# A change to a kernel

A Trainium2 kernel in raw Bass. Each change is traced through the code before it is run; then its result is given, and at the end why.

## The inputs

From the reference program:

~~~python
D_MODEL = 2048
BATCH = 1
SEQ = 256
DEPTH = 1
D_CONV = D_MODEL // 2
CONV_GROUPS = 16
CONV_WIDTH = 3
D_ATTN = D_MODEL - D_CONV
N_HEADS = 8
HEAD_DIM = D_ATTN // N_HEADS
D_MIX = D_CONV + D_ATTN
D_IN = 4 * D_CONV + 4 * D_ATTN
MOBA_BLOCK = 256
MOBA_TOPK = 3
Q_CHUNK = 64
EPS = 1e-6
CTX_LEN = 256
GRID_W = 64
HEAD_DIM_2 = 64
N_Q_HEADS = D_MODEL // (2 * HEAD_DIM_2)
N_KV_HEADS = N_Q_HEADS // 4
ATTN_WIDTH = N_Q_HEADS * HEAD_DIM_2
KV_WIDTH = N_KV_HEADS * HEAD_DIM_2
POOL_WINDOWS = (2, 4, 8, 16)
POOL_GROUPS = len(POOL_WINDOWS)
POOL_WIDTH = D_MODEL - ATTN_WIDTH
POOL_GROUP_DIM = POOL_WIDTH // POOL_GROUPS
MIX_WIDTH = ATTN_WIDTH + POOL_WIDTH
IN_WIDTH = ATTN_WIDTH + 2 * KV_WIDTH + POOL_WIDTH
D_FF = 4 * D_MODEL
WINDOW = 128
BLOCK = 128
ROPE_BASE = 10000.0
N_MOD = 6
NEG_INF = -1e30
_drawn_inputs = setup_inputs
def setup_inputs(seed=0):
    out = dict(first_inputs(seed))
    for name, value in second_inputs(seed + 1).items():
        if name != "x":
            out[name + "_2"] = value
    return out
def setup_inputs(seed=0):
    import zlib
    import numpy as np
    out = dict(_drawn_inputs(seed))
    spreads = {}
    factors = {'ctx_2': 4.045,
     'norm_attn_w_2': 8.0,
     'norm_mlp_w_2': 7.36,
     'attn_sink_2': 8.0,
     'pool_scale_2': 3.065,
     'final_norm_w_2': 2.915}
    for name, (base, spread) in spreads.items():
        noise = np.random.default_rng([zlib.crc32(name.encode()), seed]).standard_normal(out[name].shape)
        drawn = base * np.exp(spread * noise) if base else spread * noise
        out[name] = __import__('jax').numpy.asarray(drawn.astype(out[name].dtype))
    for name, factor in factors.items():
        out[name] = (out[name] * factor).astype(out[name].dtype)
    return out
~~~

## The kernel

This version passes the check below. Parts that the changes do not touch are left out, as marked.

~~~python
from contextlib import ExitStack, contextmanager
import numpy as np
import concourse.bass as bass
from concourse import mybir
ALU = mybir.AluOpType
ACT = mybir.ActivationFunctionType
AX = mybir.AxisListType
F32 = mybir.dt.float32
F32R = mybir.dt.float32r
BF16 = mybir.dt.bfloat16
P = 128
T = 256
D = 2048
KT = D // P
HALF = KT // 2 * P
# ... lines 16 to 19 left out
CONV_TILES = 8
UNITS_IN, UNITS_OUT = 64, 16
UNITS_KV, UNITS_Q, UNITS_U = 8, 8, 8
MLP_GROUPS = 4
U_OUT1 = UNITS_IN
U_KV = U_OUT1 + UNITS_OUT
U_Q = U_KV + UNITS_KV
U_POOL = U_Q + UNITS_Q
U_OUT2 = U_POOL + UNITS_U
# ... lines 29 to 34 stand in the diff
VEC = {}
_at = 0
for _name, _n in (("gain1", 16), ("conv_w", 24), ("conv_gain", 8), ("attn_gain", 8), ("q_gain", 1), ("k_gain", 1),
                  ("norm_attn", 16), ("norm_mlp", 16), ("b_ada", 96), ("pool_scale", 8), ("final", 16),
                  ("c", 16), ("c_ctx", 16)):
    VEC[_name] = _at
    _at += _n
NVEC = _at
ADA_TILES = 96
# ... lines 44 to 46 left out
LAPS = {
    "act q": {"p_turned": 4, "p_copied": 4, "hi_done": 4, "values": 2, "nt_hi": 2, "tile": 2, "es_ready": 2, "probs_ready": 8},
    "act up": {"relu_done": 2, "nt_hi": 2, "hi_done": 4},
    "act down": {"hi_done": 4},
    "act last down": {"hi_done": 4, "sqs": 2, "sq_ready": 2},
    "dve w_out": {"nt_ready": 4, "lo_done": 8, "nt": 4, "inC": 4, "sqs": 4, "sq_added": 4},
    "dve q": {"p_turned": 4, "p_copied2": 4, "rot": 2, "seq": 14, "rope_done": 2, "qr_ready": 2, "nt": 2, "inB": 2, "scores": 8, "negmax_ready": 2, "lo_done": 4, "tile": 2, "probs_scaled": 8},
    "dve w_out_2": {"lo_done": 8, "sqs": 4, "sq_added": 4, "x_hi": 4, "inA": 4},
    "dve up": {"relu_done": 2, "seq": 2, "lo_done": 4, "nt": 2, "inB": 2},
    "dve down": {"seq": 2, "lo_done": 4},
    "dve gate down": {"seq": 4, "lo_done": 8, "gate_taken": 2},
    "dve last down": {"seq": 6, "lo_done": 4, "sqs": 2, "sq_added": 2},
}
class Turns:
    def __init__(self):
        self.base, self.i, self.per, self.local = {}, None, {}, {}
    def value(self, name, back=0):
        v = self.base.get(name, 0) + self.local.get(name, 0) - back
        if self.i is None or not self.per.get(name, 0):
# ... lines 66 to 85 left out
def program(nc, t_in, out):
    with ExitStack() as ctx:
        def sb(name, shape, dt=F32):
            return ctx.enter_context(nc.sbuf_tensor(name, shape, dt))
        def sem(name):
            return ctx.enter_context(nc.semaphore(name))
        resid = sb("resid", [P, KT, T])
        actA_all = sb("actA", [P, KT * WIDE], F32R)
        actA = actA_all[:, 0:KT * 2 * T].rearrange("p (k n) -> p k n", k=KT)
# ... lines 95 to 97 left out
        hi = sb("hi", [P, RING, HALF], F32R)
        lo = sb("lo", [P, RING, HALF], F32R)
        ada_raw = sb("ada_raw", [P, 2, 4, 512])
        vec = sb("vec", [P, NVEC])
# ... lines 102 to 105 left out
        ones = sb("ones", [P, P])
# ... lines 107 to 110 left out
        ss = sb("ss", [P, 12])
# ... lines 112 to 115 left out
        t4 = sb("t4", [P, 4, T])
        sq = sb("sq", [P, 2, T])
        sm = sb("sm", [P, 48])
        W = sb("W", [P, 4096])
# ... lines 120 to 135 left out
        y2 = W[:, 2048:2560].rearrange("p (s t) -> p s t", s=2)
        qr = W[:, 2560:2816]
        t2a, t2b = W[:, 2816:3072], W[:, 3072:3328]
        with nc.sbuf_tensor("x_tok", [P, 2, D], F32) as x_tok, nc.sbuf_tensor("ctx_tok", [P, 2, D], F32) as ctx_tok:
            xg = x_tok[:].rearrange("p a (k t) -> p (a k) t", t=T)
        xsq = W[:].rearrange("p (k t) -> p k t", t=T)
        with nc.sbuf_tensor("mix1", [P, 4, 8, T], F32) as mix1:
            pass
        y_attn, z_attn, y_conv, z_conv = (mix1[:, i] for i in range(4))
        with nc.sbuf_tensor("actC", [P, KT, 2 * T], F32R) as actC:
            pass
        with nc.sbuf_tensor("blk2", [P, 8192], F32) as blk2:
# ... lines 148 to 159 left out
        pool_w = ada_raw[:, 0].rearrange("p k n -> p (k n)").rearrange("p (g k n) -> p g k n", g=4, k=2)
        G = [ctx.enter_context(nc.psum_tensor(f"G{i}", [P, 512], F32)) for i in range(2)]
        ADA = ctx.enter_context(nc.psum_tensor("ADA", [P, 512], F32))
        M = ctx.enter_context(nc.psum_tensor("M", [P, 512], F32))
        S = [ctx.enter_context(nc.psum_tensor(f"S{i}", [P, 512], F32)) for i in range(4)]
        BC = M[:, 0:T]
        SUMS = S[1][:, 3 * P:3 * P + 4]
        ROT = M[:, T:2 * T]
        PART = S[0][:, 3 * P:3 * P + 4]
        CTX_BC = S[3][:, T:2 * T]
        ORDER = (0, 2, 1, 3)
        small_in = sem("small_in")
# ... lines 172 to 178 stand in the diff
        hi_done = sem("hi_done")
        lo_done = sem("lo_done")
        w_used = sem("w_used")
        evac_done = sem("evac_done")
        ada_used = sem("ada_used")
        ada_copied = sem("ada_copied")
        ada_taken, part_summed, part_added = sem("ada_taken"), sem("part_summed"), sem("part_added")
        ada_summed = sem("ada_summed")
        ada_added = sem("ada_added")
# ... lines 188 to 197 left out
        nt_ready = sem("nt_ready")
        nt_hi = sem("nt_hi")
        inA, inB, inC = sem("inA"), sem("inB"), sem("inC")
# ... lines 201 to 216 left out
        out_ready, out_sent = sem("out_ready"), sem("out_sent")
        dve_seq, act_seq = sem("dve_seq"), sem("act_seq")
        block = ctx.enter_context(nc.Block())
        @block.sync
        def _(sp):
            stream, ada_w = t_in["stream"], t_in["w_ada"]
            def place(n):
                unit, half = n // 2, n % 2
                if U_Q <= unit < U_OUT2:
# ... lines 226 to 235 stand in the diff
            sp.dma_start(vec[:], t_in["vec"]).then_inc(vec_in, 16)
            for b in range(4):
                sp.dma_start(resid[:, 4 * b:4 * b + 4, :], t_in["xT"][:, 4 * b:4 * b + 4, :]).then_inc(x_in[b], 16)
                if b == 0:
# ... lines 240 to 255 stand in the diff
                    ada_load(n, 0, ada_used, n)
                elif u == U_OUT1 - 2:
                    ada_load(4 * KT, 0, ada_used, 2 * KT)
                elif u == U_KV - 4:
                    ada_load(4 * KT + 1, 1, ada_taken, 2 * KT)
                weight(2 * u % RING, 2 * u + 8)
                weight((2 * u + 1) % RING, 2 * u + 9)
            e = 2
            for u in range(U_KV, U_OUT2):
# ... lines 265 to 267 left out
                weight(2 * u % RING, 2 * u + 8)
                weight((2 * u + 1) % RING, 2 * u + 9)
            def weights(first, last):
                with sp.Fori(0, 2 * (last - first) // RING) as i:
                    for j in range(RING):
                        weight(j, i * RING + 2 * first + 8 + j)
            def gate_load(k):
                m, g = divmod(k, 4)
                src = ada_w[5 * KT:6 * KT].rearrange("(n m) p (g c) -> m g p n c", m=4, g=4)[m, g]
                if k > 1:
                    sp.wait_ge(gate_taken, 1 * (k - 1))
                sp.dma_start(ada_raw[:, k % 2], src).then_inc(gate_full[k % 2], 16)
            weights(U_OUT2, U_MLP)
            sp.wait_ge(pool_ready, 4)
# ... lines 282 to 295 left out
            for i in range(4):
                sp.wait_ge(out_ready, i + 1)
                sp.dma_start(out[:, 4 * i:4 * i + 4, :], resid[:, 4 * i:4 * i + 4, :]).then_inc(out_sent, 16)
            sp.wait_ge(out_sent, 64)
        def one(i, add=0):
            return slice(i + add, i + add + 1) if isinstance(i, int) else bass.ds(i + add if add else i, 1)
        class At:
            def __init__(self, base, per=0, i=0):
                self.base, self.per, self.i = base, per, i
            def unit(self, j, add=0, times=1):
                v = (self.base + j) * times + add
                return v if isinstance(self.i, int) and not self.i else self.i * (self.per * times) + v
# ... lines 308 to 311 left out
        def _(pool):
            pool.memset(neg_half[:], -0.5).then_inc(const_ready, 1)
            pool.memset(ms[:], 1.0).then_inc(const_ready, 1)
            pool.memset(ss[:], 0.0).then_inc(const_ready, 1)
# ... lines 316 to 324 left out
            pool.memset(W[:, 2816:2818], 0.0).then_inc(pad_ready, 1)
# ... lines 326 to 328 left out
            for s in range(4):
                pool.dma_start(ctx_raw[:, s], t_in["ctxT"][:, s]).then_inc(ctx_full[s], 16)
            with pool.Fori(0, 3) as i:
                for s in range(4):
                    pool.wait_ge(inC, i * 4 + s + 1)
                    pool.dma_start(ctx_raw[:, s:s + 1], t_in["ctxT"][:, bass.ds(i * 4 + 4 + s, 1)]).then_inc(ctx_full[s], 16)
            power(13)
            pool.wait_ge(w_used, 2 * U_KV + 8)
            pool.dma_start(inv_count, t_in["inv_count"]).then_inc(blk2_in, 16)
            pool.dma_start(rope, t_in["rope"]).then_inc(blk2_in, 16)
            pool.dma_start(rot, t_in["rot"]).then_inc(blk2_in, 16)
            pool.dma_start(sinks, t_in["sinks"]).then_inc(blk2_in, 16)
            pool.memset(upad2, 0.0).then_inc(sink_ready, 1)
            pool.wait_ge(ada_used, 2 * KT + KT)
            pool.dma_start(pool_w, t_in["pool_w"]).then_inc(pool_in, 16)
            pool.wait_ge(w_used, 2 * U_OUT2 + 2)
# ... lines 345 to 349 left out
        def _(pe):
            turn = Turns()
            def half_unit(at, j, half, x, ready=None, ready_base=0, extra=0):
                slot = (2 * j + half) % RING
                pe.wait_ge(lo_done, at.unit(j, 1 + half, 2))
                if half == 0 and not (isinstance(at.i, int) and at.base + j < 2):
                    pe.wait_ge(evac_done, at.unit(j, -1))
                bank, wide = G[j % 2][:, 0:T], G[j % 2][:, 0:T + extra]
                for n in range(KT // 2):
                    k = half * KT // 2 + n
                    if ready is not None:
                        pe.wait_ge(ready, ready_base + k + 1)
                    cols = slice(n * P, (n + 1) * P)
                    pe.matmul(wide, hi[:, slot, cols], x[:, k, 0:T + extra], start=(k == 0), stop=False, skip_group_check=True)
                    pe.matmul(wide, lo[:, slot, cols], x[:, k, 0:T + extra], start=False, stop=False, skip_group_check=True)
                    m = pe.matmul(bank, hi[:, slot, cols], x[:, k, T + extra:2 * T + extra], start=False, stop=(k == KT - 1),
                                  skip_group_check=True)
                m.then_inc(w_used, 1)
            def unit(at, j, x, ready=None, ready_base=0, ada=None):
                half_unit(at, j, 0, x, ready, ready_base)
                if ada is not None:
                    if ada % KT == 0 and ada > 0:
                        ada_turn()
                    else:
                        ada_rows(ada)
                half_unit(at, j, 1, x, ready, ready_base)
                if ada is not None and ada % KT == 0 and ada > 0:
                    ada_rows(ada)
            def pair_unit(at, j, x, ready=None, ready_base=0):
                pe.wait_ge(lo_done, at.unit(j, 2, 2))
                pe.wait_ge(evac_done, at.unit(j, -1))
                bank = G[j % 2]
                for k in range(KT):
                    slot, n = (2 * j + k // 8) % RING, k % 8
                    if ready is not None:
                        pe.wait_ge(ready, ready_base + k + 1)
                    cols = slice(n * P, (n + 1) * P)
                    pe.matmul(bank[:], hi[:, slot, cols], x[:, k, :], start=(k == 0), stop=False, skip_group_check=True)
                    m = pe.matmul(bank[:, 0:T], lo[:, slot, cols], x[:, k, 0:T], start=False, stop=(k == KT - 1),
                                  skip_group_check=True)
                    if n == 7:
                        m.then_inc(w_used, 1)
            def ada_rows(n):
                block, k = divmod(n, KT)
                if n == 0:
                    pe.wait_ge(c_ready, 2)
                elif k == 0:
                    pe.wait_ge(ada_added, block)
                slot, load = (0, n + 1) if n < 2 * KT else (n % 2, 2 * KT + (n - 2 * KT) // 2 + 1)
                pe.wait_ge(ada_full[slot], 16 * load)
                for g in range(4):
                    m = pe.matmul(ADA[32 * g:32 * g + 32, :], cpad[:, 4 * (k % 4) + g, 6 - 2 * (k // 4):38 - 2 * (k // 4)], ada_raw[:, slot, g, :],
                                  start=(k == 0), stop=(k == KT - 1), tile_position=(0, 32 * g), skip_group_check=True)
                m.then_inc(ada_used, 1)
            def ada_turn():
                pe.wait_ge(ada_copied, turn.next("block"))
                for m in range(4):
                    x = pe.matmul(ADA[:, 8 * m:8 * m + 8], adas[:, m * P:(m + 1) * P], sel8[:], start=(m == 0), stop=(m == 3),
                                  skip_group_check=True)
                x.then_inc(ada_summed, 1)
            def part_sums(n):
# ... lines 411 to 413 left out
                for m in range(4):
                    x = pe.matmul(PART[:, m:m + 1], part[:, m * P:(m + 1) * P], ones[:, 0:1], start=(m == 0), stop=(m == 3),
                                  skip_group_check=True)
                x.then_inc(part_summed, 1)
            def token_sums(tiles, wait_sq=True):
# ... lines 419 to 421 left out
                if not (isinstance(n, int) and n == 0):
                    pe.wait_ge(sum_taken, n)
                for c, x in enumerate(tiles):
                    m = pe.matmul(SUMS[:, c:c + 1], x, ones[:, 0:1], start=(c == 0), stop=(c == len(tiles) - 1),
                                  skip_group_check=True)
                m.then_inc(sum_ready, 1)
            def broadcast(dst=BC):
                pe.wait_ge(diag_ready, turn.next("norm"))
                pe.matmul(dst, ones[:], diag, start=True, stop=True, skip_group_check=True).then_inc(bc_ready, 1)
            def head_scores():
                pe.wait_ge(qk_ready, turn.next("head"))
                pe.matmul(S[0][:, 0:P], qg[:, 0:P], kn[:, 0:P], start=True, stop=False, skip_group_check=True)
                pe.matmul(S[0][:, 0:P], maskb[:, 0], maskb[:, 1], start=False, stop=False, skip_group_check=True)
                pe.matmul(S[0][:, P:3 * P], qg[:, P:T], kn[:], start=False, stop=False, skip_group_check=True)
                pe.matmul(S[0][:, T:3 * P], maskb[:, 0], maskb[:, 1], start=False, stop=True,
                          skip_group_check=True).then_inc(scores_ready, 1)
# ... lines 438 to 442 left out
                    m = pe.transpose(S[1][:, n * P:(n + 1) * P], P1[:, n * P:(n + 1) * P], ident[:])
                m.then_inc(p_turned, 1)
            def head_values():
                pe.wait_ge(p_copied, turn.value("head"))
                pe.wait_ge(v_copied, turn.value("head"))
                pe.matmul(S[3][:, 0:T], Vt1[:, 0:P], PT1[:, 0:T], start=True, stop=False, skip_group_check=True)
                pe.matmul(S[3][:, P:T], Vt1[:, P:T], PT1[:, T:3 * P], start=False, stop=True,
                          skip_group_check=True).then_inc(head_ready, 1)
# ... lines 451 to 462 stand in the diff
                    broadcast(CTX_BC)
                if prev and h % 2 == 0:
                    part_sums(h // 2 - 1)
                unit(at, 2, actA, ada=2 * h + 1)
                if prev:
                    head_values()
                token_sums(ss0 + ss1)
                unit(at, 3, actA)
                broadcast()
                if prev:
                    token_sums(ss0)
            def conv_body(h):
                at, tail, last = At(4 * h), h == HEADS, h == HEADS + CONV_TILES - 1
                if tail:
                    half_unit(at, 0, 0, actA)
                    ada_turn()
                    half_unit(at, 0, 1, actA)
                    head_scores()
                else:
                    unit(at, 0, actA, ada=2 * h)
                if h == HEADS + 1:
                    token_sums(ss1)
                unit(at, 1, actA)
                if tail:
                    head_turn()
                    ada_rows(2 * h)
                if h == HEADS + 1:
                    broadcast()
                if h % 2 == 0:
                    part_sums(h // 2 - 1)
                unit(at, 2, actA, ada=2 * h + 1)
                if tail:
                    head_values()
                half_unit(at, 3, 0, actA)
                if last:
                    token_sums(ss1)
                half_unit(at, 3, 1, actA)
                if tail:
                    token_sums(ss0)
# ... lines 502 to 518 stand in the diff
            broadcast()
            def out_tiles(n, ks, ready=False):
                at, bank = At(U_OUT1), G[n % 2][:, 0:T]
                for k in ks:
                    if ready:
                        pe.wait_ge(inB, k + 1)
                    slot, cols = (2 * n + k // 8) % RING, slice(k % 8 * P, (k % 8 + 1) * P)
                    pe.matmul(bank, hi[:, slot, cols], actB[:, k, 0:T], start=(k == 0), stop=False, skip_group_check=True)
                    pe.matmul(bank, lo[:, slot, cols], actB[:, k, 0:T], start=False, stop=False, skip_group_check=True)
                    m = pe.matmul(bank, hi[:, slot, cols], actB[:, k, T:2 * T], start=False, stop=(k == KT - 1),
                                  skip_group_check=True)
                return m
            for n in range(2):
                pe.wait_ge(lo_done, 2 * (U_OUT1 + n) + 1)
                pe.wait_ge(evac_done, U_OUT1 + n - 1)
                m = out_tiles(n, range(8), n == 0)
                if n == 0:
                    m.then_inc(w_used, 1)
            for n in range(2):
                pe.wait_ge(lo_done, 2 * (U_OUT1 + n) + 2)
                out_tiles(n, range(8, KT - 1), n == 0)
            out_tiles(0, (KT - 1,), True).then_inc(w_used, 2)
            out_tiles(1, (KT - 1,)).then_inc(w_used, 1)
            for n in range(2, UNITS_OUT):
                unit(At(U_OUT1), n, actB)
# ... lines 544 to 554 left out
            def rotate(y, evacuated):
# ... lines 556 to 559 left out
                pe.matmul(ROT, rot, y, start=True, stop=True, skip_group_check=True).then_inc(rot_ready, 1)
# ... lines 561 to 585 left out
            def tile_scores(s):
                pe.wait_ge(qr_ready, turn.next("tile"))
                for t in range(2):
                    for h in range(2):
                        rows = slice(64 * h, 64 * h + 64)
                        bank = S[2 * h + t]
# ... lines 592 to 594 left out
                for t in range(2):
                    for h in range(2):
                        cols = slice(P, T) if t == 0 else slice(0, P)
                        pe.matmul(S[2 * h + t][:, cols], maskb[:, 0], maskb[:, 2 + t], start=False, stop=True,
                                  skip_group_check=True).then_inc(scores_ready, 1)
# ... lines 600 to 630 left out
            def tiles_of(n, ks, first=False, last=False):
                bank = G[n % 2][:, 0:T]
                for k in ks:
# ... lines 634 to 637 left out
                    slot, cols = 2 * n + k // 8, slice(k % 8 * P, (k % 8 + 1) * P)
                    pe.matmul(bank, hi[:, slot, cols], actB[:, k, 0:T], start=(first and k == ks[0]), stop=False, skip_group_check=True)
                    pe.matmul(bank, lo[:, slot, cols], actB[:, k, 0:T], start=False, stop=False, skip_group_check=True)
                    m = pe.matmul(bank, hi[:, slot, cols], actB[:, k, T:2 * T], start=False, stop=(last and k == ks[-1]),
                                  skip_group_check=True)
# ... lines 643 to 672 left out
            pe.wait_ge(lo_done, at.unit(0, 2, 2))
# ... lines 674 to 678 left out
            pe.wait_ge(lo_done, at.unit(1, 2, 2))
# ... lines 680 to 683 left out
            tiles_of(0, (7,)).then_inc(w_used, 1)
            tiles_of(1, (7,))
            tiles_of(0, (8, 9), last=True).then_inc(w_used, 2)
            tiles_of(1, (8, 9), last=True).then_inc(w_used, 1)
# ... lines 688 to 701 left out
            def gate_sums():
                pe.wait_ge(gate_taken, KT)
                for m in range(KT):
                    x = pe.matmul(S[0][:, m:m + 1], gate_part[:, m * P:(m + 1) * P], ones[:, 0:1], start=(m == 0), stop=(m == KT - 1),
                                  skip_group_check=True)
# ... lines 707 to 735 left out
        def _(act):
            turn = Turns()
            def own(event):
                act.wait_ge(event, turn.next(event.name))
            def copy(dst, src):
                return act.activation(dst, src, ACT.Copy)
            def split(at, j, half=1):
                slot = (2 * j + half) % RING
                act.wait_ge(raw_full[slot], at.loads(j, half) * 16)
                act.wait_ge(w_used, at.unit(j, 1 + half, 2))
                copy(hi[:, slot], raw[:, slot]).then_inc(hi_done, 1)
                own(hi_done)
            def evacuated(at, j):
                act.wait_ge(evac_done, at.unit(j, 1))
            def evacuate(at, j, dst, func=ACT.Copy):
                act.wait_ge(w_used, at.unit(j, 2, 2))
                if not (isinstance(at.i, int) and at.base + j < 1):
                    act.wait_ge(evac_done, at.unit(j))
                act.activation(dst, G[j % 2][:, 0:T], func).then_inc(evac_done, 1)
# ... lines 755 to 759 left out
            def high(dst, src):
                act.wait_ge(nt_ready, turn.next("nt"))
                copy(dst, src).then_inc(nt_hi, 1)
                own(nt_hi)
            def shifted_high(dst, src, shift):
                act.wait_ge(nt_ready, turn.next("nt"))
                act.activation(dst, src, ACT.Identity, bias=shift).then_inc(nt_hi, 1)
                own(nt_hi)
            def part_load(n, row):
                act.wait_ge(ada_taken, n)
                src = t_in["w_ada"][row] if isinstance(row, int) else t_in["w_ada"][bass.ds(row, 1)].rearrange("a p n -> (a p) n")
                act.dma_start(ada_raw[:, 1].rearrange("p k n -> p (k n)"), src).then_inc(ada_full[1], 16)
            def head_probs():
                act.wait_ge(negmax_ready, turn.next("head"))
                act.activation(P1[:, 0:P], S[0][:, 0:P], ACT.Exp, bias=sm[:, 2:3], scale=sm[:, 4:5], accum_out=sm[:, 6:7])
                act.activation(P1[:, P:3 * P], S[0][:, P:3 * P], ACT.Exp, bias=sm[:, 3:4], scale=sm[:, 5:6],
                               accum_out=sm[:, 7:8]).then_inc(probs_ready, 1)
# ... lines 777 to 784 left out
            def sums_used():
                n = turn.value("sum")
                if not (isinstance(n, int) and n == 0):
                    act.wait_ge(sum_ready, n)
                turn.next("sum")
            def head_out(dst):
# ... lines 791 to 794 left out
                act.activation(sq[:, 0], S[3][:, 0:T], ACT.Square).then_inc(sq_ready, 1)
                own(sq_ready)
            def head_body(n, prev):
# ... lines 798 to 801 left out
                if prev is not None:
# ... lines 803 to 805 left out
                if prev is not None:
                    head_probs()
                split(at, 1, 0)
                evacuate(at, 1, yk)
                split(at, 1)
                if prev is not None:
                    head_copies()
                evacuated(at, 1)
                sums_used()
# ... lines 815 to 825 stand in the diff
                    act.wait_ge(z_used, turn.value("z_exp"))
                evacuate(at, 3, yz)
                split(at, 3)
                act.activation(ze, yz, ACT.Exp, scale=-1.0).then_inc(z_exp, 1)
                own(z_exp)
            def conv_body(n, tail, i, block=None):
                at = At(4 * n)
                y = y_conv[:, 0:1] if tail else y_conv[:, i:i + 1]
                if block is not None:
# ... lines 835 to 843 left out
                if i in (2, 3):
                    b = 4 * (i - 2)
                    high(actB[:, b:b + 4, 0:T], z_attn[:, b:b + 4])
# ... lines 847 to 858 left out
                act.activation(sq[:, 1:2], y, ACT.Square).then_inc(sq_ready, 1)
# ... lines 860 to 869 left out
                act.activation(ze, yz, ACT.Exp, scale=-1.0).then_inc(z_exp, 1)
                own(z_exp)
                if last:
                    high(actB[:, 8:12, 0:T], z_conv[:, 0:4])
                    high(actB[:, 12:15, 0:T], z_conv[:, 4:7])
                    split(at, 3)
                    high(actB[:, 15:16, 0:T], t4[:, 3:4])
            act.wait_ge(const_ready, 4)
            act.activation(sm[:, 40:44], neg_half[:], ACT.Exp).then_inc(table_ready, 1)
            act.wait_ge(table_ready, 1)
            act.wait_ge(vec_in, 16)
            cc = VEC["c"]
            act.activation(sm[:, 0:32], vec[:, cc:cc + 32], ACT.Exp, scale=-1.0).then_inc(c_exp, 1)
            own(c_exp)
            for b in range(4):
# ... lines 885 to 901 stand in the diff
            conv_body(8, True, None, 0)
            for n in range(9, 16):
                conv_body(n, False, n - 8)
            def square(at, j, src):
                n = turn.next("sqs")
                evacuated(at, j)
                act.wait_ge(sq_added, n)
                act.activation(src[0], src[1], ACT.Square).then_inc(sq_ready, 1)
                own(sq_ready)
            def out_body(at, i, ctx_too):
                for j in range(4):
                    u = slice(i * 4 + j, i * 4 + j + 1) if isinstance(i, int) else bass.ds(i * 4 + j, 1)
                    split(at, j, 0)
                    split(at, j)
                    if ctx_too:
                        shifted_high(actC[:, u, 0:T], t4[:, 3:4], adav[:, 1, u])
                    if not ctx_too:
                        evacuated(at, j)
                        act.activation(actU[:, u, 0:T], resid[:, u], ACT.Copy, scale=scale_m[:, u]).then_inc(x_hi, 1)
                        own(x_hi)
                    square(at, j, (sq[:, j % 2:j % 2 + 1], resid[:, u]))
# ... lines 923 to 952 left out
            def pool_high(i):
                for m in range(2):
                    act.wait_ge(pool_taken, 2 * i + m + 1)
                    copy(actB[:, 8 + 2 * (3 - i) + m, 0:T], t4[:, m]).then_inc(nt_hi, 1)
# ... lines 957 to 965 left out
            for s in range(8):
# ... lines 967 to 982 left out
                for c in ORDER:
                    act.activation(probs[:, c], S[c][:], ACT.Exp, bias=sm[:, 8 + c:9 + c], scale=HD2 ** -0.5,
                                   accum_out=sm[:, 20 + c:21 + c]).then_inc(probs_ready, 1)
# ... lines 986 to 1001 left out
            act.wait_ge(w_used, 2 * U_OUT2)
# ... lines 1003 to 1006 left out
            for g in range(MLP_GROUPS):
                base = U_MLP + 2 * KT * g
                with turn.lap(act, 8, "act up") as i:
                    for j in range(2):
# ... lines 1011 to 1015 left out
                        act.activation(t4[:, j], scaled[:, j], ACT.Relu, bias=sm[:, 40 + j:41 + j]).then_inc(relu_done, 1)
                        own(relu_done)
                        act.activation(actB[:, bass.ds(i * 2 + j, 1), 0:T], t4[:, j:j + 1], ACT.Square).then_inc(nt_hi, 1)
# ... lines 1019 to 1030 left out
        def _(dve):
            turn = Turns()
            turn.base[sq_added.name] = 2
            def own(event):
                dve.wait_ge(event, turn.next(event.name))
            BC3 = BC.rearrange("p (a t) -> p a t", a=1)
            CTX_BC3 = CTX_BC.rearrange("p (a t) -> p a t", a=1)
            def seq(ins):
                ins.then_inc(dve_seq, 1)
                dve.wait_ge(dve_seq, turn.next("seq"))
            def tt(dst, a, b, op):
                return dve.tensor_tensor(dst, a, b, op)
            def split(at, j, half=1):
                slot = (2 * j + half) % RING
                dve.wait_ge(hi_done, at.unit(j, 5 + half, 2))
                tt(lo[:, slot], raw[:, slot], hi[:, slot], ALU.subtract).then_inc(lo_done, 1)
                own(lo_done)
            def summed(at, j):
                dve.wait_ge(w_used, at.unit(j, 2, 2))
                dve.wait_ge(evac_done, at.unit(j))
                return G[j % 2][:, 0:T].rearrange("p (a t) -> p a t", a=1)
            def evacuated(at, j):
                dve.wait_ge(evac_done, at.unit(j, 1))
            def low(dst_hi, dst_lo, src, done, tiles=1):
                dve.wait_ge(nt_hi, turn.next("nt"))
                tt(dst_lo, src, dst_hi, ALU.subtract).then_inc(done, tiles)
                for _ in range(tiles):
                    n = turn.next(done.name)
                dve.wait_ge(done, n)
# ... lines 1060 to 1063 left out
            def diagonal(cols):
                dve.wait_ge(rstd_ready, turn.next("norm"))
                for t in range(2):
                    ins = dve.tensor_scalar(diag[:, t * P:(t + 1) * P], ident[:], rr[:, cols + t:cols + t + 1], None, ALU.mult)
                ins.then_inc(diag_ready, 1)
# ... lines 1069 to 1072 left out
            def take_sums(dst, src, add=True):
                dve.wait_ge(sum_ready, turn.next("sum"))
                if add:
                    tt(dst, dst, src, ALU.add).then_inc(sum_taken, 1)
# ... lines 1077 to 1080 left out
            def norm_tiles(first, n, gain, shift, src=resid):
                for k in range(first, first + n):
                    ins = dve.scalar_tensor_tensor(t4[:, k % 4], src[:, k], gain(k), BC, ALU.mult, ALU.mult)
                    ins.then_inc(nt_ready, 1)
# ... lines 1085 to 1090 left out
            def col(name, k=0, n=1):
                a = VEC[name]
                return vec[:, a + k:a + k + n] if isinstance(k, int) else vec[:, bass.ds(k + a, n)]
# ... lines 1094 to 1099 left out
            def ada_add(n, block):
                dve.wait_ge(ada_summed, n + 1)
                both = ADA[:, 0:32].rearrange("p (g m r) -> p r m g", m=4, r=2)
                tiles = slice(block * KT, (block + 1) * KT)
                for r in range(2):
                    ins = tt(adav[:, r, tiles].rearrange("p (m g) -> p m g", m=4), both[:, r],
                             col("b_ada", block * KT, KT).rearrange("p (m g) -> p m g", m=4), ALU.add)
                ins.then_inc(ada_added, 1)
                own(ada_added)
            def part_take(n):
                if n % 4 == 0 and n:
                    dve.wait_ge(part_summed, n // 4)
                dve.wait_ge(ada_full[1], 16 * (n + 1))
# ... lines 1113 to 1122 left out
            def part_add(n):
                dve.wait_ge(part_summed, n + 1)
                at = 2 * KT + 4 * n
                tt(adav[:, 0, at:at + 4], PART, col("b_ada", at, 4), ALU.add).then_inc(part_added, 1)
# ... lines 1127 to 1141 left out
            def head_body(n):
                at, prev, h = At(4 * n), n > 0, slice(n, n + 1)
# ... lines 1144 to 1165 left out
                dve.scalar_tensor_tensor(kn, yk, col("k_gain"), BC, ALU.mult, ALU.mult).then_inc(qk_ready, 1)
# ... lines 1167 to 1173 left out
            def normed(tiles, z, n):
                bc = BC3.to_broadcast([P, n, T])
                tt(z[:, tiles], z[:, tiles], bc, ALU.mult).then_inc(nt_ready, 1)
                own(nt_ready)
            def conv_body(j):
# ... lines 1179 to 1192 left out
                if tail:
                    dve.wait_ge(pad_ready, 1)
                tt(upad[:, 2:2 + T], yk, yq, ALU.mult)
                w = VEC["conv_w"]
                seq(dve.tensor_copy(cw, vec[:, w + 3 * j:w + 3 * j + 3]))
# ... lines 1198 to 1200 left out
                if j == 1:
                    take_sums(ss[:, 6:8], SUMS[:, 0:2])
# ... lines 1203 to 1209 left out
                tt(y, qg.rearrange("p (a t) -> p a t", a=1), yv.rearrange("p (a t) -> p a t", a=1), ALU.mult).then_inc(x_new, 1)
# ... lines 1211 to 1218 left out
                seq(dve.scalar_tensor_tensor(z_conv[:, j], y_conv[:, j], col("conv_gain", j), z_conv[:, j], ALU.mult, ALU.mult))
                if tail:
                    take_sums(ss[:, 4:6], SUMS[:, 0:2])
                    attended(HEADS - 1)
                    mean_square(ss[:, 4:6], HEADS * HD1)
                    diagonal(0)
                else:
                    take_sums(ss[:, 6:8], SUMS[:, 0:2])
                if j in (1, 2):
                    if j == 1:
                        dve.wait_ge(bc_ready, turn.value("norm"))
# ... lines 1230 to 1245 stand in the diff
            seq(dve.reciprocal(sm[:, 0:32], sm[:, 0:32]))
# ... lines 1247 to 1274 stand in the diff
            mean_square(ss[:, 2:4], D)
            diagonal(0)
            for n in range(1, HEADS):
                head_body(n)
            for n in range(CONV_TILES):
                conv_body(n)
            at = At(4 * HEADS + 4 * (CONV_TILES - 1))
            take_sums(ss[:, 6:8], SUMS[:, 0:2])
            dve.wait_ge(sum_taken, turn.value("sum"))
            mean_square(ss[:, 6:8], CONV_TILES * P)
            diagonal(0)
            dve.wait_ge(bc_ready, turn.value("norm"))
            normed(slice(0, 4), z_conv, 4)
            normed(slice(4, 7), z_conv, 3)
            dve.scalar_tensor_tensor(t4[:, 1], y_conv[:, 7], col("conv_gain", 7), BC, ALU.mult, ALU.mult)
            low(actB[:, 8:12, 0:T], actB[:, 8:12, T:2 * T], z_conv[:, 0:4], inB, 4)
            low(actB[:, 12:15, 0:T], actB[:, 12:15, T:2 * T], z_conv[:, 4:7], inB, 3)
            split(at, 3)
            silu(t4[:, 2:3])
            dve.wait_ge(z_used, turn.value("z"))
            tt(t4[:, 3:4], t4[:, 2:3], t4[:, 1:2], ALU.mult).then_inc(nt_ready, 1)
            own(nt_ready)
            def add_squares(s):
                dve.wait_ge(sq_ready, turn.next("sqs") + 2 * HEADS + CONV_TILES)
                tt(sqsum[:], sqsum[:], sq[:, s], ALU.add).then_inc(sq_added, 1)
                own(sq_added)
            def modulation_ready():
                ada_add(1, 1)
                for r in range(2):
                    dve.scalar_tensor_tensor(scale_a[:, r], adav[:, r, SC_A:SC_A + KT], 1.0, col("norm_attn", 0, KT), ALU.add,
                                             ALU.mult).then_inc(scale_ready, 1)
                    own(scale_ready)
            def out_lap(at, i, first=False):
                for j in range(4):
                    u = bass.ds(i * 4 + j, 1) if not isinstance(i, int) else slice(i * 4 + j, i * 4 + j + 1)
# ... lines 1310 to 1316 left out
                    tt(resid[:, u], resid[:, u], summed(at, j), ALU.add).then_inc(evac_done, 1)
                    dve.wait_ge(ctx_full[j], i * 16 + 16)
                    dve.scalar_tensor_tensor(t4[:, 3:4], ctx_raw[:, j:j + 1], scale_a[:, 1, u], CTX_BC3, ALU.mult,
                                             ALU.mult).then_inc(nt_ready, 1)
# ... lines 1321 to 1333 left out
            def scaled_rope(y, dst, done=None):
                dve.wait_ge(rot_ready, turn.next("rot"))
                seq(tt(t2b, y, rope[:, 0], ALU.mult))
                tt(t2a, ROT, rope[:, 1], ALU.mult).then_inc(rope_done, 1)
                own(rope_done)
                dve.wait_ge(rope_done, turn.value("rot"))
                ins = tt(dst, t2a, t2b, ALU.add)
                if done is not None:
                    ins.then_inc(done, 1)
# ... lines 1343 to 1355 left out
            def tile_softmax(s):
                for c in ORDER:
                    dve.wait_ge(scores_ready, turn.next("scores") + HEADS)
                    ins = dve.reduce_max(sm[:, c:c + 1], S[c][:], AX.X)
# ... lines 1360 to 1372 left out
            def window(i):
# ... lines 1374 to 1377 left out
                for m in range(2):
# ... lines 1379 to 1387 left out
                    ins = tt(pooled[:, m], other[:, 0:T], upad2[:, m, inner], ALU.subtract)
                    if m == 0:
                        seq(ins)
                ins.then_inc(pooled_ready, 1)
# ... lines 1392 to 1451 left out
            with turn.lap(dve, 4, "dve w_out_2") as i:
                at = At(U_OUT2, 4, i)
                for j in range(4):
                    u = bass.ds(i * 4 + j, 1)
                    split(at, j, 0)
                    dve.scalar_tensor_tensor(resid[:, u], summed(at, j), adav[:, 0, bass.ds(i * 4 + G_A + j, 1)],
                                             resid[:, u], ALU.mult, ALU.add).then_inc(evac_done, 1)
                    split(at, j)
                    dve.wait_ge(x_hi, turn.next("x_hi"))
                    dve.scalar_tensor_tensor(actU[:, u, T + 2:], resid[:, u], scale_m[:, u], actU[:, u, 0:T], ALU.mult,
                                             ALU.subtract).then_inc(inA, 1)
# ... lines 1463 to 1471 left out
            for g in range(MLP_GROUPS):
                base = U_MLP + 2 * KT * g
                with turn.lap(dve, 8, "dve up") as i:
                    for j in range(2):
# ... lines 1476 to 1479 left out
                        tt(scaled[:, j], G[j % 2][:, 0:T], rstd_bc, ALU.mult).then_inc(evac_done, 1)
# ... lines 1481 to 1484 left out
                def down(at, j, u, splits, gate, final=None, last=False):
# ... lines 1486 to 1490 left out
                    if gate is None:
                        seq(tt(acc[:, u], acc[:, u], summed(at, j), ALU.add))
                        tt(acc[:, u], acc[:, u], second, ALU.add).then_inc(evac_done, 1)
# ... lines 1494 to 1504 left out
                if g < 2:
                    if g == 0:
                        dve.wait_ge(gate_zero, 1)
                    with turn.lap(dve, 4, "dve gate down") as i:
                        for j in range(4):
                            down(At(base + KT, 4, i), j, bass.ds(i * 4 + j, 1), True, None)
                            if j % 2:
                                slot = j // 2
                                dve.wait_ge(gate_full[slot], i * 16 + 16 * (4 * g + 1))
# ... lines 1514 to 1538 left out
            for b in range(4):
                tiles = slice(4 * b, 4 * b + 4)
                tt(resid[:, tiles], resid[:, tiles], BC3.to_broadcast([P, 4, T]), ALU.mult).then_inc(out_ready, 1)
# ... lines 1542 to 1574 left out
def kernel(**inputs):
# ... lines 1576 to 1597 left out
    w_ada = a["w_ada_2"][0].reshape(4, 4, P, 24, 512).transpose(3, 0, 2, 1, 4).reshape(96, P, D)
    conv_w = a["conv_w"][0].reshape(3, 8, P).transpose(2, 1, 0).reshape(P, 24)
    vec = np.concatenate([_tiles(a["norm_gain"][0]), conv_w, _tiles(a["conv_out_gain"][0]), _tiles(a["attn_out_gain"][0]),
# ... lines 1601 to 1623 left out
~~~

## The check

Each version is built for the chip and then run in the instruction-level simulator with its race detector on. The run must end, and the outputs must be finite and agree with the reference within bounds. A version can fail by a data race, a semaphore race, a deadlock, NaN or inf, wrong values, a read of memory that it has not written, or a refusal by the build. The simulator fills memory that was never written with NaN and refuses most reads of bytes that still belong to an earlier tile.

## Change 1, to the kernel above

~~~diff
--- before.py
+++ after.py
@@ -29,6 +29,8 @@
 U_MLP = U_OUT2 + UNITS_OUT
 UNITS = U_MLP + MLP_GROUPS * 2 * KT
 RING = 4
+FIRST = (0, 2, 1, 3)
+XGROUPS = ((0, 2), (2, 2), (4, 4), (8, 4), (12, 4))
 WINDOWS = (2, 4, 8, 16)
 PAD = 8
 WIDE = 2 * T + 2
@@ -172,7 +174,8 @@
         vec_in, mask_in, ctxtok_in, pool_in, blk2_in = (
             sem(n) for n in ("vec_in", "mask_in", "ctxtok_in", "pool_in", "blk2_in"))
         x_in = [sem(f"x_in{b}") for b in range(4)]
-        xsq_ready, x_summed, pad_ready, table_ready = (sem(n) for n in ("xsq_ready", "x_summed", "pad_ready", "table_ready"))
+        xsq_ready, xsq_added, x_summed, xg_ready, pad_ready, table_ready = (sem(n) for n in (
+            "xsq_ready", "xsq_added", "x_summed", "xg_ready", "pad_ready", "table_ready"))
         raw_full = [sem(f"raw_full{i}") for i in range(RING)]
         ada_full = [sem(f"ada_full{i}") for i in range(2)]
         ctx_full = [sem(f"ctx_full{i}") for i in range(4)]
@@ -226,10 +229,11 @@
                     s = (unit - U_Q) // 2
                     unit = U_Q + s if (unit - U_Q) % 2 == 0 else U_POOL + 2 * (3 - s // 2) + s % 2
                 return 2 * unit + half
-            def weight(slot, n, first=False):
+            def weight(slot, n, first=False, free=None):
                 row = place(n) if isinstance(n, int) else sp.snap(n)
                 if not first:
-                    free = n - 3 if isinstance(n, int) else sp.snap(n - 3)
+                    if free is None:
+                        free = n - 3 if isinstance(n, int) else sp.snap(n - 3)
                     sp.wait_ge(lo_done, free)
                 src = stream[row] if isinstance(row, int) else stream[bass.ds(row, 1)].rearrange("a p n -> (a p) n")
                 sp.dma_start(raw[:, slot, :], src).then_inc(raw_full[slot], 16)
@@ -240,16 +244,17 @@
                     sp.dma_start(ones[:], t_in["ones"]).then_inc(small_in, 16)
             sp.dma_start(ident[:], t_in["ident"]).then_inc(small_in, 16)
             for s in range(RING):
-                weight(s, s, first=True)
+                weight(FIRST[s], FIRST[s], first=True)
             sp.dma_start(maskb[:], t_in["masks"]).then_inc(mask_in, 16)
-            sp.dma_start(ctx_tok[:], t_in["ctx_tok"]).then_inc(ctxtok_in, 16)
             def ada_load(row, slot, event=None, value=0):
                 if event is not None:
                     sp.wait_ge(event, value)
                 sp.dma_start(ada_raw[:, slot].rearrange("p k n -> p (k n)"), ada_w[row]).then_inc(ada_full[slot], 16)
-            for n in range(RING, 2 * RING):
-                weight(n % RING, n)
             ada_load(0, 0)
+            for i, n in enumerate(FIRST):
+                weight(n, RING + n, free=i + 1)
+                if i == 1:
+                    sp.dma_start(ctx_tok[:], t_in["ctx_tok"]).then_inc(ctxtok_in, 16)
             for u in range(U_KV):
                 n = u // 2 + 1
                 if u < U_OUT1 - 2 and u % 2 == 0:
@@ -451,12 +456,39 @@
             ss0 = [sq[:, 0, 0:P], sq[:, 0, P:T]]
             ss1 = [sq[:, 1, 0:P], sq[:, 1, P:T]]
             ssum = [sqsum[:, 0:P], sqsum[:, P:T]]
+            def first_tiles(n, ks, ready=False):
+                bank = G[n][:, 0:T]
+                for k in ks:
+                    if ready:
+                        pe.wait_ge(inA, k + 1)
+                    slot, cols = 2 * n + k // 8, slice(k % 8 * P, (k % 8 + 1) * P)
+                    pe.matmul(bank, hi[:, slot, cols], actA[:, k, 0:T], start=(k == 0), stop=False, skip_group_check=True)
+                    pe.matmul(bank, lo[:, slot, cols], actA[:, k, 0:T], start=False, stop=False, skip_group_check=True)
+                    m = pe.matmul(bank, hi[:, slot, cols], actA[:, k, T:2 * T], start=False, stop=(k == KT - 1),
+                                  skip_group_check=True)
+                return m
+            def first_units():
+                for b in range(4):
+                    if b in (0, 2):
+                        pe.wait_ge(lo_done, 2 if b == 0 else 4)
+                    ks = range(4 * b, 4 * b + 4)
+                    if b < 3:
+                        m = first_tiles(0, ks, True)
+                        if b == 1:
+                            m.then_inc(w_used, 1)
+                        first_tiles(1, ks)
+                        if b == 2:
+                            ada_rows(0)
+                first_tiles(0, ks, True).then_inc(w_used, 2)
+                first_tiles(1, ks).then_inc(w_used, 1)
             def head_body(h):
                 at, prev = At(4 * h), h > 0
-                unit(at, 0, actA, None if prev else inA, ada=2 * h)
                 if prev:
+                    unit(at, 0, actA, ada=2 * h)
                     head_scores()
-                unit(at, 1, actA)
+                    unit(at, 1, actA)
+                else:
+                    first_units()
                 if prev:
                     head_turn()
                 if h == 1:
@@ -502,17 +534,17 @@
                 elif not last:
                     token_sums(ss1)
             pe.wait_ge(small_in, 32)
-            for k in range(KT):
-                if k % 4 == 0:
-                    pe.wait_ge(xsq_ready, k // 4 + 1)
+            for b in range(4):
+                pe.wait_ge(xsq_added, b + 1)
                 for t in range(2):
-                    m = pe.matmul(SUMS[:, t:t + 1], xsq[:, k, t * P:(t + 1) * P], ones[:, 0:1], start=(k == 0 and t == 0),
-                                  stop=(k == KT - 1 and t == 1), skip_group_check=True)
+                    m = pe.matmul(SUMS[:, t:t + 1], t4[:, b, t * P:(t + 1) * P], ones[:, 0:1], start=(b == 0 and t == 0),
+                                  stop=(b == 3 and t == 1), skip_group_check=True)
             m.then_inc(x_summed, 1)
             broadcast()
-            pe.wait_ge(mask_in, 16)
             for h in range(HEADS):
                 head_body(h)
+                if h == 0:
+                    pe.wait_ge(mask_in, 16)
             for h in range(CONV_TILES):
                 conv_body(HEADS + h)
             ada_turn()
@@ -815,11 +847,15 @@
                 act.activation(sq[:, 0], yq, ACT.Square)
                 act.activation(sq[:, 1], yk, ACT.Square).then_inc(sq_ready, 1)
                 own(sq_ready)
+                if not n:
+                    ctx_squares(0)
                 split(at, 2, 0)
                 evacuate(at, 2, yv)
                 split(at, 2)
                 if prev is not None:
                     head_out(prev)
+                else:
+                    ctx_squares(1)
                 split(at, 3, 0)
                 part_load(2 * n + 1, 2 * KT + 2 * n + 1)
                 if prev is not None:
@@ -885,17 +921,28 @@
                 act.wait_ge(x_in[b], 16)
                 act.activation(xsq[:, 4 * b:4 * b + 4], resid[:, 4 * b:4 * b + 4, :], ACT.Square).then_inc(xsq_ready, 1)
                 own(xsq_ready)
-            for n in range(RING):
+            def hi_first(n):
                 act.wait_ge(raw_full[n], 16)
                 copy(hi[:, n], raw[:, n]).then_inc(hi_done, 1)
                 own(hi_done)
-            for b in range(4):
-                high(actA[:, 4 * b:4 * b + 4, 0:T], xg[:, 4 * b:4 * b + 4])
-            act.wait_ge(ctxtok_in, 16)
-            for t in range(2):
-                act.activation(W[:, 0:D], ctx_tok[:, t], ACT.Square, accum_out=ss[:, 2 + t:3 + t]).then_inc(act_seq, 1)
+            hi_first(0)
+            hi_first(2)
+            for k in range(12, KT):
+                ins = act.activation(xg[:, k], resid[:, k], ACT.Copy, scale=vec[:, VEC["gain1"] + k:VEC["gain1"] + k + 1])
+            ins.then_inc(xg_ready, 1)
+            own(xg_ready)
+            for a, n in XGROUPS[:3]:
+                high(actA[:, a:a + n, 0:T], xg[:, a:a + n])
+            hi_first(1)
+            high(actA[:, 8:12, 0:T], xg[:, 8:12])
+            hi_first(3)
+            high(actA[:, 12:16, 0:T], xg[:, 12:16])
+            act.dma_start(ada_raw[:, 1].rearrange("p k n -> p (k n)"), t_in["w_ada"][2 * KT]).then_inc(ada_full[1], 16)
+            def ctx_squares(t):
+                if t == 0:
+                    act.wait_ge(ctxtok_in, 16)
+                act.activation(ctx_tok[:, t], ctx_tok[:, t], ACT.Square, accum_out=ss[:, 2 + t:3 + t]).then_inc(act_seq, 1)
                 act.wait_ge(act_seq, turn.next("seq"))
-            act.dma_start(ada_raw[:, 1].rearrange("p k n -> p (k n)"), t_in["w_ada"][2 * KT]).then_inc(ada_full[1], 16)
             head_body(0, None)
             for n in range(1, HEADS):
                 head_body(n, y_attn[:, n - 1:n])
@@ -1230,16 +1277,26 @@
                     normed(slice(4 * j - 4, 4 * j), z_attn, 4)
                 part_take(2 * n + 1)
             def lo_first(n):
-                dve.wait_ge(hi_done, n + 1)
+                dve.wait_ge(hi_done, FIRST.index(n) + 1)
                 tt(lo[:, n], raw[:, n], hi[:, n], ALU.subtract).then_inc(lo_done, 1)
                 own(lo_done)
-            def x_normed(b):
-                tiles = slice(4 * b, 4 * b + 4)
-                tt(xg[:, tiles], xg[:, tiles], BC3.to_broadcast([P, 4, T]), ALU.mult).then_inc(nt_ready, 1)
+            def x_gain(b):
+                dve.wait_ge(x_in[b], 16)
+                for k in range(4 * b, 4 * b + 4):
+                    ins = dve.tensor_scalar(xg[:, k], resid[:, k], col("gain1", k), None, ALU.mult)
+                return ins
+            def x_squares(b):
+                dve.wait_ge(xsq_ready, b + 1)
+                dve.reduce_sum(t4[:, b], xsq[:, 4 * b:4 * b + 4].rearrange("p k t -> p t k"), AX.X).then_inc(xsq_added, 1)
+            def x_normed(g):
+                a, n = XGROUPS[g]
+                tiles = slice(a, a + n)
+                tt(xg[:, tiles], xg[:, tiles], BC3.to_broadcast([P, n, T]), ALU.mult).then_inc(nt_ready, 1)
                 own(nt_ready)
-            def x_low(b):
-                tiles = slice(4 * b, 4 * b + 4)
-                low(actA[:, tiles, 0:T], actA[:, tiles, T:2 * T], xg[:, tiles], inA, 4)
+            def x_low(g):
+                a, n = XGROUPS[g]
+                tiles = slice(a, a + n)
+                low(actA[:, tiles, 0:T], actA[:, tiles, T:2 * T], xg[:, tiles], inA, n)
             dve.wait_ge(const_ready, 4)
             dve.wait_ge(c_exp, 1)
             seq(dve.tensor_scalar(sm[:, 0:32], sm[:, 0:32], 1.0, None, ALU.add))
@@ -1247,28 +1304,33 @@
             for r in range(2):
                 tt(cpad[:, :, 6 + r], col("c", KT * r, KT), sm[:, KT * r:KT * (r + 1)], ALU.mult).then_inc(c_ready, 1)
                 own(c_ready)
-            for b in range(4):
-                dve.wait_ge(x_in[b], 16)
-                for k in range(4 * b, 4 * b + 4):
-                    ins = dve.tensor_scalar(xg[:, k], resid[:, k], col("gain1", k), None, ALU.mult)
-            seq(ins)
+            for b in range(2):
+                x_gain(b)
+                x_squares(b)
+            x_squares(2)
+            x_squares(3)
+            dve.wait_ge(xsq_added, 4)
+            seq(x_gain(2))
             dve.wait_ge(x_summed, 1)
             mean_square(SUMS[:, 0:2], D)
-            lo_first(0)
             dve.wait_ge(small_in, 32)
             diagonal(0)
-            lo_first(1)
+            lo_first(0)
             dve.wait_ge(bc_ready, 1)
             x_normed(0)
             x_normed(1)
             x_low(0)
+            lo_first(2)
             x_low(1)
             x_normed(2)
             x_normed(3)
             x_low(2)
+            lo_first(1)
+            dve.wait_ge(xg_ready, 1)
+            x_normed(4)
             x_low(3)
-            lo_first(2)
             lo_first(3)
+            x_low(4)
             dve.reduce_sum(sel8[:], ident[:].rearrange("p (g c) -> p c g", g=4)[:, 0:8], AX.X)
             head_body(0)
             dve.wait_ge(act_seq, 2)
~~~

### Trace

1. Hunks in order.
   - Constants `FIRST` and `XGROUPS` are added.
   - Semaphores `xsq_added` and `xg_ready` are added.
   - `weight` gains `free`.
   - SP loads raw slots in order 0, 2, 1, 3, and `ada_load(0, 0)` and `ctx_tok` move.
   - PE gains `first_tiles`/`first_units` on G[0] and G[1]. The token sums read `t4` instead of `xsq`, and the `mask_in` wait moves.
   - ACT gains `ctx_squares` inside `head_body(0)`, writing `ctx_tok` in place; `hi_first` is reordered; ACT writes xg tiles 12 to 15; five `high` calls replace four; the ada DMA moves.
   - DVE gains `x_gain`, `x_squares` and five-group norm/low calls, with `lo_first` reordered.

2. SP reloads. Is a raw slot overwritten before both readers finish? `weight(n, RING + n, free=i + 1)` gives slot 0 at `lo_done` 1, slot 2 at 2, slot 1 at 3 and slot 3 at 4. DVE runs `lo_first(0)`, `(2)`, `(1)`, `(3)`, each with `own(lo_done)`, so those values name those slots. Each lo waits `hi_done` at `FIRST.index(n) + 1`: 1, 2, 3, 4. ACT issues `hi_first(0)`, `(2)`, `(1)`, `(3)`, each with `own(hi_done)`. The readers are covered. The next load, n = 8, uses the default free 5, which is unit 2's first half in slot 0.

3. Row contents. n = 0, 2, 1, 3 goes to slot n, so slot 2 holds unit 1's first half. `first_tiles` uses `2 * n + k // 8`: unit 0 reads slots 0 and 1, unit 1 reads slots 2 and 3. They agree.

4. Sums of squares. ACT squares xsq four times, raising `xsq_ready` to 4. DVE `x_squares(b)` waits b + 1 and reduces a `[P, 256, 4]` view over its last axis into `t4[:, b]`, `[P, 256]`. All is fp32 in SBUF. PE waits `xsq_added` b + 1, then multiplies `t4[:, b, t * P:(t + 1) * P]` by a ones column. `start` holds only at b = 0, t = 0. By the Trainium skill's PSUM page that clears the bank's bits, so column 1's first product overwrites and later ones add. `stop` falls on b = 3, t = 1. The total equals the old sum of 16 tiles.

5. W reuse. Could ACT's evacuation into W land on xsq while DVE reduces it? PE passes `xsq_added` 4 before `x_summed`; DVE waits that before the norm, and w_used follows from normed tiles. Evacuation waits w_used, so every reduce has finished. The pool's memset of `W[:, 2816:2818]` has its preceding lines left out; its guard cannot be read. The meaning of `x_summed` still includes all xsq reads.

6. xg writers. DVE runs `x_gain(0)`, `(1)` and `(2)`, the last inside `seq`. The Vector queue is strict FIFO and the seq wait covers the last of the 12 writes. The Trainium skill's Vector page warns that same-engine reads need a wait; this one precedes `x_normed(0)`. Tiles 12 to 15 are ACT's: `vec_in` and `x_in[3]` were waited earlier on ACT, the final copy increments `xg_ready`, and DVE waits `xg_ready` 1 before `x_normed(4)`. `ACT.Copy` with a `[P, 1]` scale has the form already used for `scale_m`. DVE no longer waits `x_in[3]`, but reads none of those resid tiles here.

7. Handshake, tried for a cycle. DVE raises `nt_ready` to 1 and 2, then `x_low(0)` waits `nt_hi` 1. ACT has done hi slots 0 and 2 and the xg tiles before `high` number 1, with nothing waiting on PE. DVE: lo slot 2, `x_low(1)` (nt_hi 2), normed 3 and 4, `x_low(2)` (nt_hi 3), `lo_first(1)` (hi_done 3). ACT: highs 2 and 3, `hi_first(1)`, high 4 (nt_ready 4), `hi_first(3)`, high 5 (nt_ready 5). DVE: `x_normed(4)` gives 5; `x_low(3)` takes nt_hi 4; `lo_first(3)` takes hi_done 4; `x_low(4)` takes nt_hi 5. No cycle. `hi_first(1)` needs the initial load only, not the SP reloads. ACT's slices 0:2, 2:4, 4:8, 8:12, 12:16 match DVE's groups.

8. Counts. inA rises by 2, 2, 4, 4, 4 = 16, the old total. nt ends at 5 instead of 4, but `high` and `low` both take the number from `turn.next("nt")`, so later targets move together. LAPS holds per-lap counts, unaffected by a changed base.

9. PE first units. b = 0 waits `lo_done` 2 (slots 0 and 2) and inA 1 to 4; unit 1 reuses the same tiles after unit 0's waits. b = 1 ends slot 0's use with `w_used` 1. b = 2 waits `lo_done` 4, covering slots 1 and 3. b = 3 adds 2, giving 3, then 1, giving 4. ACT's split of slot 0 waits 1: unit 1 never reads slot 0. Slot 2 waits 3, and its last read, unit 1 at k = 7, was issued before the matmul that brings 3; the TensorE page says matmuls complete in program order. Slot 1 at 2 arrives with 3. Slot 3 waits 4. Evacuating G[0] waits 2, after `stop` at k = 15. The two groups lie in different banks, so one start cannot clear the other. Unit 2 then waits `evac_done` 1 before reusing G[0].

10. `ada_rows(0)` between b = 2 and b = 3 waits `c_ready` 2 and `ada_full[0]` 16. SP issues that load before any `lo_done` wait. SP's later `ada_load(1, 0, ada_used, 1)` waits for this matmul, which needs only the first four slots. No loop forms.

11. Masks. `mask_in` now follows `head_body(0)`. In that body `head_scores` is under `if prev`, so maskb's first read still comes after the wait.

12. `ctx_squares`. Does the in-place write touch live data? ctx_tok's bytes are handed on to mix1's latter half if addresses are reused in order, hence y_conv and z_conv. The printed writers of those are conv bodies and, behind them, the `normed` calls on z_conv, all after head 0. ACT waits `ctxtok_in` 16; SP issues the DMA after `lo_done` 2, which nothing in ctx_squares gates. `act_seq` reaches 1 and 2, both inside head 0 (`if not n`, and `else` of `prev is not None`); DVE waits `act_seq` 2 after its own head_body(0). The hidden part of DVE's head 0 shows no dependence on ss columns 2 and 3.

13. BC lifetime. `x_normed(4)` reads M after first_units may begin, but those write G and ADA; PE's next printed broadcast comes after unit 3, which lies beyond inA 16. t4 is read by PE before x_summed, so its next DVE writer is ordered.

14. Two more semaphores and no new buffer: space does not change. The riskiest access is ACT overwriting hi slots 0 to 3 under interleaved PE reads, closed by `then_inc(w_used, 1)` on unit 0's b = 1 group, `then_inc(w_used, 2)` on unit 0's last group and `then_inc(w_used, 1)` on unit 1's. No printed line leads to a fault, so the forecast is a pass, with small doubt left for the unseen lines.

Verdict before the run: it passes the check (chance of passing: 85 in 100).

### Result

The version passed the check.

## Why change 1 passed

A near version deadlocked:

~~~text
DeadlockException: Deadlock detected!
simulate(): machine quiescent with 12 timeline(s) still parked — deadlock:
  Core 0: ACT waits for PE, PE waits for DVE, DVE waits for ACT.
  The program has branches, so an instruction said to be still to come may never run.
  Core 0: ACT is stuck at I-9115 (Activation, kernel.py:775): w_used (Sem128) is 0 and must be >= 1. PE I-1144 (Matmult, kernel.py:467) would add 1, but comes 37 instructions after I-1099, where PE is stuck; 264 more instructions would add to it.
[cut]
~~~

From that version to this one:

~~~diff
--- before.py
+++ after.py
@@ -541,6 +541,4 @@
                                   stop=(b == 3 and t == 1), skip_group_check=True)
             m.then_inc(x_summed, 1)
-            broadcast()
-            pe.wait_ge(mask_in, 16)
             broadcast()
             for h in range(HEADS):
~~~

The pass depends on pairing. Each PE `broadcast` waits `diag_ready` for `turn.next("norm")`, so it needs its own DVE `diagonal`. Before the first units, DVE runs one `diagonal(0)`, after `mean_square(SUMS[:, 0:2], D)`, and PE runs one `broadcast()`, after `x_summed`. PE then enters `first_units`, and its `m.then_inc(w_used, 1)` lets ACT refill `hi[:, 0]`.

The near version had two `broadcast()` calls there. The second would wait for a `diag_ready` that DVE gives only in head 0's left-out lines or at the next printed `diagonal(0)`, after `head_body(0)`. The message fits: ACT waits for `w_used` 1, which PE `I-1144` would add, 37 instructions after `I-1099`, where PE is stuck. From there to unit 0's k = 7, the printed loops issue 12 + 12 + 12 = 36 matmuls, so PE very likely stands at the extra broadcast. DVE waits for ACT, likely on `hi_done` in head 0, which ACT raises only after its `w_used` wait.

The two removed lines, the surplus `broadcast()` and the early `pe.wait_ge(mask_in, 16)`, are the whole difference. The mask wait is not in the reported cycle; masks are first read under `if prev`, after the moved wait. The deciding rule comes from the code: one broadcast per diagonal, in the same order.

On a chip. No chip run of this version is shown, and a pass in the simulator leaves that open.

The trace in hindsight. The forecast was right. Steps 7 to 9 carried it: the nt handshake of five groups, inA at 2 + 2 + 4 + 4 + 4 = 16, and `w_used` going 1, 3, 4, all agree with the code.

The gap is in step 7: it closed "No cycle" between DVE and ACT without counting PE's broadcasts against DVE's diagonals, the pairing whose breach deadlocked the near version. Step 13 noted only where the next printed broadcast stands.

Step 5's pool guard and step 12's DVE head 0 rested on left-out lines; the passing run, race detector on, showed no fault there.

To carry over. When a change reorders a start-up sequence across engines, count each engine's waits on a shared turn counter against the increments that the other engine can issue before it needs the waiter's own output.
